# A change to a kernel

A Trainium2 kernel in raw Bass. Each change is traced through the code before it is run; then its result is given, and at the end why.

## The inputs

From the reference program:

~~~python
D_MODEL = 1024
BATCH = 1
SEQ = 128
DEPTH = 2
DEC_BATCH = 1
DEC_SEQ = 256
PAST_LEN = 128
GRID_W = 64
N_MIXERS = 2
N_LAYERS_A = (DEPTH + 1) // 2
N_LAYERS_B = DEPTH // 2
HD_A = 64
H_A = D_MODEL // (2 * HD_A)
H_B = 16
HD_B = D_MODEL // H_B
NA_KH = 8
NA_KW = 16
ROPE_BASE = 10000.0
N_GROUPS = 4
EXP_PER_GROUP = 8
N_EXPERTS = N_GROUPS * EXP_PER_GROUP
TOP_K = 2
D_EXPERT = 512
MOE_BLOCK = 128
Q_BLOCK = 128
LN_EPS = 1e-5
DEEPNORM_ALPHA = (2.0 * DEPTH) ** 0.25
DEEPNORM_BETA = (8.0 * DEPTH) ** -0.25
kernel_name = 'hybrid_diffattn_natten_hmoe_prefix_step'
_drawn_inputs = setup_inputs
def setup_inputs(seed: int = 0) -> dict:
    key = jax.random.key(seed)
    ks = jax.random.split(key, 26)
    f32 = jnp.float32
    D = D_MODEL
    def nrm(k, shape, scale):
        return jax.random.normal(k, shape, f32) * scale
    return {
        'x_prompt': nrm(ks[0], (BATCH, SEQ, D), 1.0),
        'x_sample': nrm(ks[1], (DEC_BATCH, DEC_SEQ, D), 1.0),
        'cache_a_k': nrm(ks[2], (DEC_BATCH, N_LAYERS_A, PAST_LEN, 2 * H_A, HD_A), 1.0),
        'cache_a_v': nrm(ks[3], (DEC_BATCH, N_LAYERS_A, PAST_LEN, H_A, 2 * HD_A), 1.0),
        'cache_b_k': nrm(ks[4], (DEC_BATCH, N_LAYERS_B, PAST_LEN, H_B, HD_B), 1.0),
        'cache_b_v': nrm(ks[5], (DEC_BATCH, N_LAYERS_B, PAST_LEN, H_B, HD_B), 1.0),
        'c': nrm(ks[6], (DEC_BATCH, D), 1.0),
        'c_ctx': nrm(ks[7], (D,), 1.0),
        'w_ada': nrm(ks[8], (DEPTH, D, 6 * D), 0.5 * D ** -0.5),
        'b_ada': nrm(ks[9], (DEPTH, 6 * D), 0.02),
        'ln_g': 1.0 + nrm(ks[10], (DEPTH, 2, D), 0.02),
        'ln_b': nrm(ks[11], (DEPTH, 2, D), 0.02),
        'w_qkv_a': nrm(ks[12], (N_LAYERS_A, D, 3 * D), D ** -0.5),
        'lam_a': nrm(ks[13], (N_LAYERS_A, 4, HD_A), 0.1),
        'subln_a': 1.0 + nrm(ks[14], (N_LAYERS_A, 2 * HD_A), 0.02),
        'w_o_a': nrm(ks[15], (N_LAYERS_A, D, D), DEEPNORM_BETA * D ** -0.5),
        'w_qkv_b': nrm(ks[16], (N_LAYERS_B, D, 3 * D), D ** -0.5),
        'rpb_b': nrm(ks[17], (N_LAYERS_B, H_B, 2 * NA_KH - 1, 2 * NA_KW - 1), 0.02),
        'w_o_b': nrm(ks[18], (N_LAYERS_B, D, D), DEEPNORM_BETA * D ** -0.5),
        'w_rg': nrm(ks[19], (DEPTH, D, N_GROUPS), D ** -0.5),
        'b_rg': nrm(ks[20], (DEPTH, N_GROUPS), 0.01),
        'w_re': nrm(ks[21], (DEPTH, D, N_EXPERTS), D ** -0.5),
        'b_re': nrm(ks[22], (DEPTH, N_EXPERTS), 0.01),
        'w_gate': nrm(ks[23], (DEPTH, N_EXPERTS, D, D_EXPERT), D ** -0.5),
        'w_up': nrm(ks[24], (DEPTH, N_EXPERTS, D, D_EXPERT), D ** -0.5),
        'w_down': nrm(ks[25], (DEPTH, N_EXPERTS, D_EXPERT, D), DEEPNORM_BETA * D_EXPERT ** -0.5),
    }
def setup_inputs(seed=0):
    import zlib
    import numpy as np
    out = dict(_drawn_inputs(seed))
    spreads = {}
    factors = {'cache_b_k': 6.238,
     'cache_b_v': 5.197,
     'lam_a': 8.0,
     'subln_a': 31.501,
     'rpb_b': 200.0,
     'b_rg': 54.463,
     'b_re': 64.0}
    for name, (base, spread) in spreads.items():
        noise = np.random.default_rng([zlib.crc32(name.encode()), seed]).standard_normal(out[name].shape)
        drawn = base * np.exp(spread * noise) if base else spread * noise
        out[name] = jnp.asarray(drawn.astype(out[name].dtype))
    for name, factor in factors.items():
        out[name] = (out[name] * factor).astype(out[name].dtype)
    return out
~~~

## The kernel

This version passes the check below. Parts that the changes do not touch are left out, as marked.

~~~python
from contextlib import ExitStack
import math
import numpy as np
import concourse.bass as bass
from concourse import mybir
P = 128
D = 1024
KD = D // P
NT = 3
LAYERS = 2
HEADS = 16
HD = 64
# ... lines 13 to 20 left out
G = 4
BLK = P // G
FW = DE // G
W = 2 * FW
WD = D // G
NB = (NT * P * TOPK + NE * (BLK - 1)) // BLK
NBX = NB + 2
RING = 6
BASE = (RING, 0, 2 * RING)
# ... lines 30 to 50 left out
NTHR = NT * P // BLK
N_CUM = NE + BUFS
C_ID, C_POS, C_TRI, C_ONE, C_IOTA, C_TOK, C_ROPE, C_WIN, C_BASE, C_LOW, C_THR, C_SPARE, C_SKIP, C_PIECE, C_SEL, C_PAR, C_ZERO = np.cumsum(
# ... lines 54 to 62 left out
def constants():
# ... lines 64 to 66 left out
    c[:, C_POS:C_POS + P] = p[None, :] % BLK
# ... lines 68 to 82 left out
    c[:, C_THR:C_THR + NTHR] = BLK * np.arange(NTHR)[None, :]
# ... lines 84 to 86 left out
    c[:, C_SPARE] = TOPK * NT * P + 1 + p % BLK
    c[:, C_SKIP] = 2.0 * NT * P * (p % BLK)
    c[:, C_PIECE] = p // BLK
    for j in range(G):
        c[j, C_SEL + j * BLK:C_SEL + j * BLK + 2] = 1.0
    return c
def backbone_kernel(nc, x_prompt, x_sample, cache_a_k, cache_a_v, cache_b_k, cache_b_v, c, c_ctx,
# ... lines 94 to 97 left out
    with ctx:
        def sb(name, shape, dt=F32):
            return ctx.enter_context(nc.sbuf_tensor(name, shape, dt))
# ... lines 101 to 103 left out
        def sem(name):
            return ctx.enter_context(nc.semaphore(name))
        def sem2(name):
            return [sem(f"{name}_{l}") for l in range(LAYERS)]
        cst = sb("cst", [P, C_ZERO])
        x = sb("x", [P, NT, D])
        modb = sb("modb", [P, 4, D])
        wr = sb("wr", [P, LAYERS, KD, NG + NE])
        br = sb("br", [P, LAYERS, NG + NE])
        condr = sb("condr", [P, 2, KD])
        cond = sb("cond", [P, KD, BLK])
        modT = sb("modT", [P, 2, 2, KD])
        lnc = sb("lnc", [P, 2, KD])
        nmr = sb("nmr", [P, NT])
        lamb = sb("lamb", [P, 4 * HD])
        lam = sb("lam", [P, 4])
        negm = sb("negm", [P, 2, 2])
        most = sb("most", [P, 4])
        sums = sb("sums", [P, 2, 2, PAIRS])
        sqs = sb("sqs", [P, 2, 4])
        hvar = sb("hvar", [P, 4])
        hrs = sb("hrs", [P, 2, 4])
        htmp = sb("htmp", [P, 4])
        hpol = sb("hpol", [P, 4])
        subc = sb("subc", [P, KD])
        rsum = sb("rsum", [P, 2 * HEADS])
        st = sb("st", [P, 4, 6])
        mv = sb("mv", [P, NT, 2])
        var = sb("var", [P, 8])
        newt = sb("newt", [P, 8])
        rstd = sb("rstd", [P, 8])
        gatew = sb("gatew", [P, 2, NT])
        sloti = sb("sloti", [P, 2 * NT], I32)
        tokf = sb("tokf", [P, NBX + 8])
        gatef = sb("gatef", [P, NBX + 8])
# ... lines 139 to 144 stand in the diff
        qkv, hT, qT, kT, kctx, vctx, o = overlay([
            ("qkv", [P, NT, 3 * D], F32), ("hT", [P, KD, NT * P], F32), ("qT", [P, KD, NT * P], F32),
            ("kT", [P, KD, 4 * P], F32), ("kctx", [P, D], F32), ("vctx", [P, D], F32), ("o", [P, NT, D], F32)])
        sb("large_region", [P, 2 * RING * CH])
        rope, t1 = overlay([("rope", [P, 4, 512], F32), ("t1", [P, D], F32)])
        (btab,) = overlay([("btab", [P, HEADS * BM * GRID_W], F32)])
        yo, xg, place, tokens, xs, gt, _, mst, mbias, sg, hp, hm = overlay([
            ("yo", [P, 2, WD], F32), ("xg", [P, LANES, WD], F32),
            ("place", [P, NT * P], F32), ("tokens", [P, NT * P], F32), ("xs", [P, KD, BLK], F32), ("gt", [P, 2, WD], F32),
            ("small_gap", [P, 3136 - ((LANES + 4) * WD + KD * BLK + 2 * NT * P)], F32), ("mst", [P, 2, 512], F32),
            ("mbias", [G, 2, 512], F32), ("sg", [P, FW], F32), ("hp", [P, FW], F32), ("hm", [P, G, BLK], F32)])
        sb("small_region", [P, 6144])
        hTf = hT[:, :, :].rearrange("p k n -> p (k n)")
        prob = [hTf[:, 768 * i:768 * (i + 1)].rearrange("p (h n) -> p h n", h=2) for i in range(2)]
# ... lines 159 to 164 stand in the diff
        def tile_ps(t):
            return ps_t[:, 1024 * t:1024 * (t + 1)]
        def acc_at(j, t):
            return (j, t * WD) if t < 2 else (4 + j // 2, j % 2 * WD)
        def acc_tile(t):
            if t < 2:
                return ps[:, 0:G, t * WD:(t + 1) * WD]
            return ps[:, G:G + 2, :].rearrange("p b (j w) -> p (b j) w", w=WD)
        ident = cst[:, C_ID:C_ID + P]
        ones = cst[:, C_ONE:C_ONE + P]
        tri = cst[:, C_TRI:C_TRI + P]
        mdram = nc.dram_tensor("mdram", (LAYERS, 2, 6 * D), F32).ap()
        xmod = nc.dram_tensor("xmod", (NT * P, D), F32).ap()
        bpad = nc.dram_tensor("bpad", (2, HEADS * BM, BREP, P), F32).ap()
        ld_small = sem("ld_small")
        ld_x, ld_wr, cond_zero, lnc_ld = sem("ld_x"), sem("ld_wr"), sem("cond_zero"), sem("lnc_ld")
        st_land = [sem(f"st_land{i}") for i in range(RING)]
# ... lines 182 to 188 stand in the diff
        lam_rdy = sem("lam_rdy")
        pad_done, x2_done = sem("pad_done"), sem("x2_done")
        gt_ld, x2_added = sem("gt_ld"), sem("x2_added")
        bias_ld = sem("bias_ld")
        ld_cond = sem("ld_cond")
        out_done = sem("out_done")
        ctx_ld = sem2("ctx_ld")
        h_rdy, hT_ps, hT_rdy = sem2("h_rdy"), sem2("hT_ps"), sem2("hT_rdy")
        qkv_done, qkv_ev = sem2("qkv_done"), sem2("qkv_ev")
        wo_done = sem2("wo_done")
        roped = sem("roped")
# ... lines 200 to 204 left out
        rt_pe, rt_dve, rt_act = sem2("rt_pe"), sem2("rt_dve"), sem("rt_act")
        tab_rdy, tok_rdy, rt_free = sem("tab_rdy"), sem("tok_rdy"), sem("rt_free")
        lg_rdy, sel_rdy, key_rdy, key_ps = sem("lg_rdy"), sem("sel_rdy"), sem("key_rdy"), sem("key_ps")
        moe_land = [[sem(f"moe_land{l}_{i}") for i in range(RING)] for l in range(LAYERS)]
        gu_used, dn_used = sem2("gu_used"), sem2("dn_used")
        idx_rdy = sem2("idx_rdy")
        gath = [[sem(f"gath{l}_{i}") for i in range(LANES)] for l in range(LAYERS)]
        xs_rdy, sg_rdy, hm_rdy = sem2("xs_rdy"), sem2("sg_rdy"), sem2("hm_rdy")
        yo_rdy, y_added, y_third = sem2("yo_rdy"), sem2("y_added"), sem2("y_third")
        pe_steps = sem("pe_steps")
        pool_steps, sp_steps = sem("pool_steps"), sem("sp_steps")
        sq_done, sq_rdy, hn_rdy = sem("sq_done"), sem("sq_rdy"), sem("hn_rdy")
        x_rdy, nmr_rdy = sem2("x_rdy"), sem("nmr_rdy")
        h_last, y_out = sem("h_last"), sem("y_out")
        QKV_A = KD
        WO0 = [QKV_A + 12 + 4 * KD]
        ADA1 = WO0[0] + WO_N
        QKV_B = ADA1 + KD
        WO0.append(QKV_B + 12)
        MOE0 = [QKV_B, WO0[1] + WO_N]
        def qkv_chunk(l, c):
            return QKV_B + c if l else QKV_A + 3 * c + 2 * max(c - 8, 0)
        def ada_chunk(i, k):
# ... lines 228 to 242 stand in the diff
        UNITS = NT * PAIRS
        ADA_BANK = (6, 6, 7, 6, 7, 1)
        def wait_chunk(eng, n):
            eng.wait_ge(st_land[n % RING], 16 * (n // RING + 1))
        def table(eng, col, lo, hi):
            return eng.value_load(tabi[0:1, bass.ds(col, 1)] if not isinstance(col, int) else tabi[0:1, col:col + 1],
                                  min_val=lo, max_val=hi)
        def wait_apart(eng, step, s, value):
            eng.wait_ge(s, value)
            eng.sem_inc(step, 1)
        def taken(l, s, start):
            return (gu_used[l], start * 2 + (s // 2 + 1)) if s < GU else (dn_used[l], start * 2 + (s - GU + 1))
        def read_up(b):
            return b * 2 + 4
        block = ctx.enter_context(nc.Block())
        @block.sync
        def _(sp):
            def load_ada(i, k):
# ... lines 261 to 267 stand in the diff
                    .then_inc(st_land[n % RING], 16)
            for k in range(KD):
                load_ada(0, k)
            for l in range(LAYERS):
                wq = w_qkv[l].rearrange("a (k p) n -> p (a k) n", k=KD)
                for cidx in range(12):
                    n = qkv_chunk(l, cidx)
                    g, ck = cidx // 4, cidx % 4
                    sp.wait_ge(st_free, n + 1)
                    if l and cidx < RING:
                        wait_apart(sp, sp_steps, *taken(0, n % RING, n_all))
                    sp.dma_start(raw[:, n % RING, :].rearrange("p (k n) -> p k n", k=2),
                                 wq[:, 2 * ck:2 * ck + 2, g * D:(g + 1) * D]).then_inc(st_land[n % RING], 16)
# ... lines 281 to 284 left out
                for c in range(WO_N):
                    n = WO0[l] + c
                    sp.wait_ge(st_free, n + 1)
                    sp.dma_start(raw[:, n % RING, :].rearrange("p (k n) -> p k n", k=2),
                                 wo[:, 2 * c:2 * c + 2, :]).then_inc(st_land[n % RING], 16)
# ... lines 290 to 292 left out
                def load(i, e, base, freed):
                    landed = i * 16
                    for s in range(RING):
                        if freed is None:
                            last = MOE0[l] - 1 - (MOE0[l] - 1 - s) % RING if i == 1 else MOE0[l] - 1 - (KD if l == 0 else 0)
                            sp.wait_ge(st_free, RING + last + 1)
# ... lines 299 to 325 left out
                with sp.Fori(BUFS, n_load) as i:
                    load(i, table(sp, T_LIST + i, 0, NE - 1), table(sp, T_BASE + i, 0, 2 * RING),
                         table(sp, T_FREE + i, 0, NB))
                landed = n_load * 16
                for s in range(RING):
                    wait_apart(sp, sp_steps, moe_land[l][s], landed)
                for s in range(RING):
                    sp.sem_inc(moe_land[l][s], 16 * (LEAST - 2))
# ... lines 334 to 339 left out
        def _(pool):
# ... lines 341 to 348 left out
            def rows(l, cnd, vec):
                return mdram[l, cnd:cnd + 1, vec * D:(vec + 1) * D].to_broadcast([P, D])
            def load_mod(l, stage):
                for cnd in range(2):
                    for i, vec in enumerate((3 * stage + 1, 3 * stage)):
                        pool.dma_start(modb[:, 2 * cnd + i, :], rows(l, cnd, vec)).then_inc(mod_ld, 16)
            def load_gates(l):
                for cnd in range(2):
                    pool.dma_start(lnb[:, cnd, :], rows(l, cnd, 2)).then_inc(lnb_ld, 16)
            def load_gate_pieces(l):
                for cnd in range(2):
                    for j in range(G):
                        pool.dma_start(gt[j * BLK:(j + 1) * BLK, cnd, :],
                                       mdram[l, cnd:cnd + 1, 5 * D + j * WD:5 * D + (j + 1) * WD].to_broadcast([BLK, WD]))\
# ... lines 363 to 366 left out
            def chain(ins):
                pool.drain()
                return ins
            for l in range(LAYERS):
                ck, cv = ((cache_a_k, cache_a_v), (cache_b_k, cache_b_v))[l]
                if l == 0:
                    pool.wait_ge(st_free, RING + KD)
                pool.dma_start(kctx[:, :], ck[0, 0].rearrange("t h d -> t (h d)")).then_inc(ctx_ld[l], 16)
# ... lines 375 to 379 left out
                    pool.wait_ge(mblk_saved[1], 96)
                    for hf in range(2):
                        for qh in range(BREP):
                            src = bass.AP(tensor=bpad.tensor, offset=hf * HEADS * BM * BREP * P + 63 - 8 * qh,
                                          ap=[[P - 1, 8], [BREP * P, HEADS * BM], [1, GRID_W]])
                            q0 = 64 * hf + 8 * qh
                            pool.dma_start(btab[q0:q0 + 8, :].rearrange("p (a n) -> p a n", n=GRID_W), src)                                .then_inc(bias_ld, 16)
                nk, nv = ((new_a_k, new_a_v), (new_b_k, new_b_v))[l]
                pool.wait_ge(qkv_ev[l], 6)
                pool.dma_start(nk[0, 0].rearrange("t h d -> t (h d)"), qkv[:, 0, D:2 * D]).then_inc(out_done, 16)
# ... lines 390 to 395 stand in the diff
                def head_norm(q):
                    t, half = q // 2, q % 2
                    s0, ss, r = sums[:, t % 2, 0, 4 * half:4 * half + 4], sqs[:, half, :], hrs[:, half, :]
                    pool.wait_ge(exp_done[l], 4 * q + 4)
                    chain(pool.tensor_scalar(hvar[:, :], s0, EPS, None, ALU.mult))
                    chain(pool.tensor_tensor(hvar[:, :], hvar[:, :], s0, ALU.mult))
                    pool.wait_ge(sq_rdy, q + 1)
                    if q >= 2:
                        pool.wait_ge(o_ev[l], q - 1)
                    chain(pool.tensor_tensor(hvar[:, :], hvar[:, :], ss, ALU.add))
# ... lines 406 to 417 left out
                    pool.sem_inc(hn_rdy, 1)
# ... lines 419 to 429 left out
                load_affine(l, 0, modb)
# ... lines 431 to 433 left out
                def gather(b, lane):
# ... lines 435 to 438 left out
                    pool.indirect_dma_start(out=xg[:, lane, :], out_offset=None,
                                            in_=xmod.rearrange("r (j w) -> (r j) w", j=G),
                                            in_offset=bass.IndirectOffsetOnAxis(ap=at, axis=0),
                                            bounds_check=G * NT * P - 1, oob_is_err=False)\
# ... lines 443 to 453 left out
                load_affine(l, 1, modb)
# ... lines 455 to 469 left out
        def _(act):
            small = 0
            def load(dst, src):
                nonlocal small
# ... lines 474 to 477 left out
            act.dma_start(cst[:, :], consts[:, 0:C_ZERO]).then_inc(ld_x, 16)
# ... lines 479 to 482 left out
            act.activation(cond[:, :, 0:2].rearrange("p k c -> p c k"), condr[:, :, :], ACT.Silu).then_inc(cond_rdy, 1)
# ... lines 484 to 486 left out
            def take_ada(i):
                act.wait_ge(st_free, RING + ada_chunk(i, KD - 1) + 1)
                if i == 2 or i == 5:
                    act.wait_ge(mt_ps, 1 + i // 5)
                if i > 2:
                    act.wait_ge(mblk_saved[i % 2], 32 * ((i - 1) // 2))
                act.activation(mst[:, i % 2, :], ps[:, ADA_BANK[i], :], ACT.Copy).then_inc(mblk_ev, 1)
                if i:
                    act.wait_ge(mblk_ev, i + 1)
                    lo = (i % 3) * CH
                    for c in range(2):
                        act.dma_start(mdram[i // 3, c, lo:lo + CH].rearrange("(j n) -> j n", j=G), mst[c:P:BLK, i % 2, :])\
                            .then_inc(mblk_saved[i % 2], 16)
                if i == 3:
                    for r, w in enumerate((ln_g, ln_b)):
                        act.dma_start(mst[2 + r:2 * BLK:BLK, 1, :], w[0, 1].rearrange("(j n) -> j n", j=2)).then_inc(lnc_ld, 16)
# ... lines 503 to 505 left out
            take_ada(0)
# ... lines 507 to 524 left out
                                   ACT.Copy).then_inc(ready, 1)
            for l in range(LAYERS):
                if l:
                    for t in range(NT):
                        act.wait_ge(hT_ps[l], t + 1)
                        for k in range(KD // 2 if t else KD):
                            take_h(t, k).then_inc(hp_act, 1)
                for g in range(3):
                    for t in range(NT):
                        if t < NT - 1:
                            act.wait_ge(qkv_done[l], 2 * g + t + 1)
# ... lines 536 to 545 stand in the diff
                def exps(u):
                    t = u // PAIRS
                    n = keys[t]
                    e = prob[u % 2]
                    act.wait_ge(negm_rdy[l], u + 1)
                    if u >= 2:
                        act.wait_ge(pT_done[l], u - 1)
                    for h in range(2):
                        ins = act.activation(e[:, h, 0:n], ps[:, 2 * (u % 2) + h, 0:n], ACT.Exp,
                                             bias=negm[:, u % 2, h:h + 1], accum_out=sums[:, t % 2, h, u % PAIRS:u % PAIRS + 1])
                    ins.then_inc(exp_done[l], 1)
# ... lines 557 to 588 left out
                if l == 0:
                    take_ada(5)
# ... lines 591 to 598 left out
                if l == 0:
                    act.wait_ge(nmr_rdy, 1)
                    for t in range(2):
                        act.activation(x[:, t, :].rearrange("p (j w) -> p j w", j=G), acc_tile(t), ACT.Identity,
                                       bias=nmr[:, t:t + 1], scale=rstd[:, t:t + 1])\
                            .then_inc(h_rdy[1], 1)
        @block.tensor
        def _(pe):
            mm = nc.tensor.matmul
            pe.sem_inc(st_free, RING)
            for l in range(LAYERS):
                pe.sem_inc(gu_used[l], 2)
                pe.sem_inc(dn_used[l], 2)
# ... lines 612 to 624 stand in the diff
                             raw[:, n % RING, j * 512:(j + 1) * 512], start=(k == 0), stop=(k == KD - 1))
                ins.then_inc(st_free, 1)
            def by_stride(a, k):
                return a.rearrange("p (c k) -> p k c", k=KD)[:, k, :]
            def by_run(a, k):
                return a[:, k * P:(k + 1) * P]
            def transpose_tiles(src, ready, done, rows=by_stride, tiles=range(NT), least=NT):
                for t in tiles:
                    pe.wait_ge(ready, min(t + 1, least))
                    for k in range(KD):
                        ins = nc.tensor.transpose(tile_ps(t)[:, k * P:(k + 1) * P], rows(src(t), k), ident)
                    ins.then_inc(done, 1)
            def project(lhs, nk, k0, slot, last, tile_done):
                for kk in range(nk):
                    k = k0 + kk
                    for t in range(NT):
                        for hf in range(2):
                            ins = mm(ps[:, 2 * t + hf, :], lhs[:, k, t * P:(t + 1) * P],
                                     raw[:, slot, kk * D + hf * 512:kk * D + (hf + 1) * 512],
# ... lines 644 to 646 left out
                ins.then_inc(st_free, 1)
# ... lines 648 to 658 left out
            pe.wait_ge(mblk_ev, 1)
            turn_mod(0, 7)
            for l in range(LAYERS):
# ... lines 662 to 664 left out
                else:
                    pe.wait_ge(mblk_ev, 6)
                    pe.wait_ge(h_rdy[l], 2)
                    transpose_tiles(lambda t: x[:, t, :], h_rdy[l], hT_ps[l], by_run, range(2))
                    pe.wait_ge(h_last, 1)
                    transpose_tiles(lambda t: x[:, t, :], h_rdy[l], hT_ps[l], by_run, (2,), 2)
                    pe.wait_ge(hp_act, 3 * KD)
                    pe.wait_ge(hp_dve, 2 * KD)
                for g in range(3):
                    if g:
                        pe.wait_ge(qkv_ev[l], 3 * g)
                    for ck in range(4):
                        n = qkv_chunk(l, 4 * g + ck)
# ... lines 678 to 685 stand in the diff
                    pe.wait_ge(roped, 4)
                    pe.wait_ge(mblk_ev, 5)
                pe.wait_ge(qkv_ev[l], 9)
                pe.wait_ge(ctx_ld[l], 32)
                for j in range(PAIRS):
                    bq, bk = 4 + 2 * (j % 2), 5 + 2 * (j % 2)
                    if j >= 2:
                        pe.wait_ge(qT_ev[l], j - 1)
                        pe.wait_ge(kT_ev[l], j - 1)
                    for t in range(NT):
# ... lines 696 to 709 left out
                def scores(u):
# ... lines 711 to 713 left out
                    for h in range(2):
                        ins = mm(ps[:, 2 * (u % 2) + h, 0:keys[t]],
# ... lines 716 to 728 left out
                def attend(u):
# ... lines 730 to 733 left out
                    if l == 0:
                        if u % 4 == 0 and u >= 8:
                            pe.wait_ge(o_ev[l], u // 4 - 1)
                        for i in range(nk):
                            ins = mm(tile_ps(3)[:, lo:lo + P], probT[u % 2][:, 0, i * P:(i + 1) * P], values(t, i, lo, lo + P),
                                     start=(i == 0), stop=(i == nk - 1))
                    else:
                        if u >= 2:
                            pe.wait_ge(o_ev[l], u - 1)
                        for i in range(nk):
                            for h in range(2):
                                ins = mm(ps[HD * h:HD * (h + 1), 6 + u % 2, 0:P], values(t, i, lo + HD * h, lo + HD * (h + 1)),
# ... lines 746 to 756 left out
                if l == 0:
                    pe.wait_ge(mblk_ev, 4)
# ... lines 759 to 765 left out
                def wo_tile(t):
                    for c in range(WO_N):
# ... lines 768 to 770 left out
                        for kk in range(2):
                            k = 2 * c + kk
                            for hf in range(2):
                                ins = mm(ps[:, 2 * t + hf, :], oT[:, k, t * P:(t + 1) * P],
                                         raw[:, n % RING, kk * D + hf * 512:kk * D + (hf + 1) * 512],
                                         start=(k == 0), stop=(k == KD - 1))
                        if t == NT - 1:
                            ins.then_inc(st_free, 1)
# ... lines 779 to 790 left out
                def logits(t):
                    pe.wait_ge(xT_rdy[l], t + 1)
                    for k in range(KD):
                        if t == NT - 1 and k == KD // 2:
                            pe.wait_ge(xT_rdy[l], NT + 1)
                        ins = mm(ps[:, 6 if t else 7, t * w36:(t + 1) * w36], qT[:, k, t * P:(t + 1) * P], wr[:, l, k, :],
# ... lines 797 to 817 left out
                for t in range(NT):
                    mm(ps[0:NE, 5, 0:1], a_all[:, t, :], ones[:, 0:1], start=(t == 0), stop=(t == NT - 1))
                for t in range(NT):
                    ins = mm(ps[0:1, 5, 64:64 + NE], ones[:, 0:1], a_all[:, t, :], start=(t == 0), stop=(t == NT - 1))
                ins.then_inc(rt_pe[l], 1)
                def running(t):
                    for i in range(t + 1):
                        mm(ps[:, 7, t * NE:(t + 1) * NE], tri if i == t else ones, a_all[:, i, :],
# ... lines 826 to 829 left out
                mm(ps[0:NE, 3, P:P + NE], ones[0:1, 0:NE], rt[0:1, 1400:1400 + NE], start=True, stop=True)
                mm(ps[0:NE, 3, P + NE:P + NE + 1], rt[0:1, 1400:1400 + NE], ones[0:1, 0:1], start=True, stop=True)\
# ... lines 832 to 835 left out
                mm(ps[0:NE, 4, 0:2], rt[0:NE, 1440:1440 + NE], rt[0:NE, 600:602], start=True, stop=True)
                mm(ps[:, 6, 256:257], ones[0:NE, :], rt[0:NE, 601:602], start=True, stop=True)
                mm(ps[:, 3, 0:NE], rt[0:NE, 640:768], rt[0:NE, 1440:1440 + NE], start=True, stop=True).then_inc(rt_pe[l], 1)
                waves(7, 8)
                pe.wait_ge(rt_dve[l], 4)
                mm(ps[0:1, 6, T_LIST:T_LIST + NE], cst[0:NE, C_TOK:C_TOK + 1], rt[0:NE, 800:832], start=True, stop=True)
                mm(ps[0:1, 6, T_CUM:T_CUM + N_CUM], rt[0:NE, 600:601], rt[0:NE, 2304:2304 + N_CUM], start=True, stop=True)
                mm(ps[0:1, 6, T_NBLK:T_NBLK + 1], rt[0:NE, 600:601], ones[0:NE, 0:1], start=True, stop=True)\
                    .then_inc(rt_pe[l], 1)
                for i in range(2 * NT):
                    pe.wait_ge(rt_dve[l], 5 + i)
                    ins = mm(ps[:, 7, 64:64 + NBX], rt[:, 2400 + i * P:2400 + (i + 1) * P],
                             rt[:, 3200 + i * NBX:3200 + (i + 1) * NBX], start=(i == 0), stop=(i == 2 * NT - 1))
                ins.then_inc(rt_pe[l], 1)
                if l == 0:
                    pe.wait_ge(mblk_ev, 6)
                pe.wait_ge(yo_rdy[l], 1)
                pe.sem_inc(y_added[l], 1)
                pe.wait_ge(mod_used, l + 1)
                for j in range(G):
                    mm(ps[:, j, :].rearrange("p (t w) -> p t w", t=2), ident, x[:, 0:2, j * WD:(j + 1) * WD],
                       start=True, stop=False)
                for bank in range(G, 2 * NT):
                    mm(ps[:, bank, :], place[:, 0:P], cst[:, 0:512], start=True, stop=False)
                pe.wait_ge(rt_dve[l], 11)
                for i in range(2 * NT):
                    ins = mm(ps[:, 7, 0:NBX], rt[:, 2400 + i * P:2400 + (i + 1) * P],
# ... lines 863 to 869 left out
                def add_block(b, last=False):
                    wait_apart(pe, pe_steps, y_added[l], b + 1)
                    pe.wait_ge(yo_rdy[l], b + 1)
                    for n, step in enumerate((((0, 2), (1, 0), (2, 2), (3, 0)), ((0, 0), (1, 1), (2, 0), (3, 1)),
# ... lines 874 to 876 left out
                        for j, t in step:
                            bank, at = acc_at(j, t)
                            ins = mm(ps[:, bank, at:at + WD], place[j * BLK:(j + 1) * BLK, t * P:(t + 1) * P],
                                     yo[j * BLK:(j + 1) * BLK, min(t, 1), :], start=False,
# ... lines 881 to 884 left out
                def gate_up(b, slot, landed):
                    pe.wait_ge(xs_rdy[l], b + 1)
                    for half in range(2):
# ... lines 888 to 890 left out
                        for kk in range(4):
                            k = 4 * half + kk
                            for j in range(G):
                                ins = mm(ps[j * BLK:(j + 1) * BLK, 6, 0:W].rearrange("p (a f n) -> p a f n", a=2, f=G),
                                         xs[:, k, :],
                                         w[:, :, kk * DE:(kk + 1) * DE].rearrange("p a (f j n) -> p a f j n", f=G, j=G)
                                         [:, :, :, j, :], start=(k == 0), stop=(k == KD - 1))
                        ins.then_inc(gu_used[l], 1)
                def down(b, slot, landed):
                    pe.wait_ge(hm_rdy[l], b + 1)
                    for c in range(2):
                        pe.wait_ge(moe_land[l][GU + c], landed)
                        for q in range(2):
                            for j in range(G):
                                ins = mm(ps[j * BLK:(j + 1) * BLK, 7, 0:WD], hm[:, 2 * c + q, :],
# ... lines 906 to 923 left out
                for bank in range(G, 2 * NT):
                    ins = mm(ps[:, bank, :], ident, x[:, 2, (bank - G) * 512:(bank - G + 1) * 512], start=False, stop=False)
                ins.then_inc(x2_added, 1)
                pe.wait_ge(x2_added, l + 1)
                with pe.Fori(0, n_duo) as duo:
                    for turn in range(2):
                        expert(n_trip * BUFS + duo * 2 + turn, turn)
                add_block(table(pe, T_NALL, 24, NB + LEAST - 2), True)
        @block.vector
        def _(dve):
            v = nc.vector
            def chain(ins):
# ... lines 936 to 941 stand in the diff
                v.tensor_scalar(modT[:, 1, :, :].rearrange("p c (h k) -> p c h k", h=2), mt[:, 1, 0:2], 1.0, None, ALU.add)
                dve.drain()
            def take_h(t, k):
                c = min(t, 1)
                v.tensor_scalar(hT[:, k, t * P:(t + 1) * P], tile_ps(t)[:, k * P:(k + 1) * P], modT[:, 1, c, k:k + 1],
                                modT[:, 0, c, k:k + 1], ALU.mult, ALU.add).then_inc(hp_dve, 1)
            dve.wait_ge(mt_ps, 1)
            take_mod(7)
            dve.sem_inc(mt_rdy, 1)
            for k in range(KD):
# ... lines 952 to 970 left out
            def fold(l, stage):
                dve.wait_ge(lnb_ld, 128 * l + 64)
                dve.wait_ge(mod_ld, 64 * (l + 1))
                for sc in (0, 2):
                    chain(v.scalar_tensor_tensor(t1[:, :], modb[:, sc, :], 1.0, lnb[:, 3, :], ALU.add, ALU.mult))
                    v.tensor_tensor(modb[:, sc + 1, :], t1[:, :], modb[:, sc + 1, :], ALU.add)
                    chain(v.scalar_tensor_tensor(modb[:, sc, :], modb[:, sc, :], 1.0, lnb[:, 2, :], ALU.add, ALU.mult))
            def layer_norm_rows(l):
                dve.wait_ge(lnb_ld, 128 * l + 64)
                for t in range(NT):
# ... lines 981 to 983 left out
                    else:
                        dve.wait_ge(st_free, RING + MOE0[l] - (KD if l == 0 else 0))
# ... lines 986 to 989 left out
                    dve.drain()
# ... lines 991 to 994 left out
                    chain(v.scalar_tensor_tensor(t1[:, :], x[:, t, :], mv[:, t, 0:1], modb[:, sc, :], ALU.subtract, ALU.mult))
                    v.scalar_tensor_tensor(o[:, t, :], t1[:, :], r, modb[:, sc + 1, :], ALU.mult, ALU.add)\
                        .then_inc(xm_rdy[l], 1)
                    dve.drain()
# ... lines 999 to 1001 left out
                dve.sem_inc(mod_used, 1)
# ... lines 1003 to 1012 left out
            def measure(t):
                parts = [ps[:, j, t * WD:(t + 1) * WD] for j in range(G)] if t < 2 else [ps[:, G + i, :] for i in range(2)]
                for i, part in enumerate(parts):
                    v.bn_stats(st[:, i, :], part)
                dve.drain()
                chain(v.bn_aggr(mv[:, t, :], st[:, 0:len(parts), :].rearrange("p a b -> p (a b)")))
            def in_pieces(row):
                return row.rearrange("p (j w) -> p j w", j=G)
            def finish(t):
                chain(v.scalar_tensor_tensor(in_pieces(t1[:, :]), acc_tile(t), mv[:, t, 0:1], in_pieces(modb[:, 2, :]),
                                             ALU.subtract, ALU.mult))
                v.scalar_tensor_tensor(x[:, t, :], t1[:, :], rstd[:, t:t + 1], modb[:, 3, :], ALU.mult, ALU.add)\
                    .then_inc(x_rdy[1], 1)
                dve.drain()
# ... lines 1027 to 1032 stand in the diff
                                .rearrange("p h a b j -> p (h a) b j")
                            tb = C_ROPE + (t - 1) * 64
                            cosb = cst[:, tb:tb + 32].unsqueeze(1).to_broadcast([P, HEADS, 32])\
                                .rearrange("p h (a j) -> p h a j", a=2)
                            sinb = cst[:, tb + 32:tb + 64].unsqueeze(1).to_broadcast([P, HEADS, 32])\
                                .rearrange("p h (a j) -> p h a j", a=2)
                            x1, x2 = (hv[:, :, b, :].rearrange("p (h a) j -> p h a j", a=2) for b in range(2))
                            tmp = [rope[:, i, :].rearrange("p (h a j) -> p h a j", h=HEADS, a=2) for i in range(4)]
                            v.tensor_tensor(tmp[0], x1, cosb, ALU.mult)
                            v.tensor_tensor(tmp[1], x2, sinb, ALU.mult)
                            v.tensor_tensor(tmp[2], x2, cosb, ALU.mult)
                            chain(v.tensor_tensor(tmp[3], x1, sinb, ALU.mult))
# ... lines 1045 to 1050 stand in the diff
                        part = btab[:, f * 512:(f + 1) * 512].rearrange("p (a n) -> p a n", n=GRID_W)
                        v.tensor_tensor(part, part, cst[:, C_WIN:C_WIN + GRID_W].unsqueeze(1).to_broadcast([P, 8, GRID_W]),
                                        ALU.add)
                    dve.drain()
                for j in range(PAIRS):
                    dve.wait_ge(qk_ps[l], 2 * j + 2)
                    v.tensor_copy(kT[:, j, :], ps[:, 5 + 2 * (j % 2), :]).then_inc(kT_ev[l], 1)
                def maxima(u):
                    t, j = u // PAIRS, u % PAIRS
                    n = keys[t]
                    sc = ps[:, 2 * (u % 2):2 * (u % 2) + 2, :]
# ... lines 1062 to 1071 left out
                    dve.drain()
# ... lines 1073 to 1086 left out
                def take_o(q):
# ... lines 1088 to 1099 left out
                    dve.drain()
                    dve.sem_inc(o_ev[l], 1)
                    if half:
                        dve.sem_inc(o_rdy[l], 1)
# ... lines 1104 to 1150 left out
                for t in range(NT):
                    v.tensor_scalar(tokens[:, t * P:(t + 1) * P], cst[:, C_IOTA:C_IOTA + P], float(t * P), None, ALU.add)
# ... lines 1153 to 1155 left out
                dve.drain()
                dve.sem_inc(yo_rdy[l], 1)
# ... lines 1158 to 1164 left out
                iota = cst[:, C_IOTA:C_IOTA + P]
# ... lines 1166 to 1169 left out
                def first_max(vals, n, mx, one):
                    tmp = col(288, NT * n).rearrange("p (t n) -> p t n", t=NT)
                    low = cst[:, C_LOW:C_LOW + n].unsqueeze(1).to_broadcast([P, NT, n])
# ... lines 1173 to 1226 left out
                chain(v.tensor_scalar(rt[0:NE, 608:608 + NTHR], cst[0:NE, C_THR:C_THR + NTHR], cnt, None, ALU.is_lt))
                chain(v.tensor_reduce(rt[0:NE, 600:601], rt[0:NE, 608:608 + NTHR], AX, ALU.add))
                v.tensor_copy(rt[0:NE, 601:602], rt[0:NE, 608:609])
                v.tensor_scalar(rt[0:NE, 640:768], cst[0:NE, C_ONE:C_ONE + P], rt[0:NE, 600:601], None, ALU.mult)
# ... lines 1231 to 1233 left out
                dve.sem_inc(rt_dve[l], 1)
# ... lines 1235 to 1246 left out
                dve.drain()
                dve.sem_inc(rt_dve[l], 1)
                sp_ = col(928, 96).rearrange("p (t e) -> p t e", t=NT)
                chain(v.tensor_copy(sp_, ps[:, 7, 0:96].rearrange("p (t e) -> p t e", t=NT)))
                chain(v.tensor_scalar(col(768, NE), ps[:, 3, 0:NE], float(BLK), None, ALU.mult))
# ... lines 1252 to 1257 left out
                v.tensor_single_scalar(si[:, 0:6], sloti[:, :], BLK.bit_length() - 1, op=ALU.arith_shift_right)
                chain(v.tensor_single_scalar(si[:, 6:12], sloti[:, :], BLK - 1, op=ALU.bitwise_and))
# ... lines 1260 to 1262 left out
                for k in range(TOPK):
                    v.tensor_scalar(rowf.rearrange("p (t k) -> p t k", k=TOPK)[:, :, k], cst[:, C_TOK:C_TOK + NT],
                                    1.0 + k * NT * P, None, ALU.add)
                dve.drain()
                for i in range(2 * NT):
                    v.tensor_scalar(col(2400 + i * P, P), cst[:, C_POS:C_POS + P], sf[:, 6 + i:7 + i], None, ALU.is_equal)
# ... lines 1269 to 1277 left out
                chain(v.scalar_tensor_tensor(tok, empty, cst[:, C_SKIP:C_SKIP + 1], tokf[:, 0:NBX], ALU.mult, ALU.add))
                chain(v.tensor_scalar(tok, tok, 0.0, float(G), ALU.max, ALU.mult))
                v.tensor_scalar(toki[:, 0:NBX], tok, cst[:, C_PIECE:C_PIECE + 1], None, ALU.add).then_inc(tok_rdy, 1)
                v.scalar_tensor_tensor(a_slot, a_slot, 0.0, col(1700, 2 * NT).unsqueeze(2).to_broadcast([P, 2 * NT, NBX]),
                                       ALU.is_gt, ALU.mult).then_inc(rt_dve[l], 1)
                count, third, rest, spare, more, turned = (one_row(a, 1) for a in range(2045, 2051))
                di = one_row(2044, 1).bitcast(I32)
                dummies, cum, paired, tail = (one_row(a, N_CUM) for a in (1500, 1600, 1640, 1680))
                chain(v.tensor_scalar(count, ps[0:1, 6, 256:257], float(LEAST), None, ALU.max))
                chain(v.tensor_scalar(di, count, 43.0, None, ALU.mult))
                v.tensor_tensor(spare, count, ps[0:1, 6, 256:257], ALU.subtract)
# ... lines 1289 to 1291 left out
                chain(v.scalar_tensor_tensor(rest, third, -float(BUFS), count, ALU.mult, ALU.add))
# ... lines 1293 to 1302 left out
                chain(v.tensor_scalar(paired, cst[0:1, C_PAR:C_PAR + N_CUM], rest, float(BASE[0]), ALU.is_equal, ALU.mult))
                chain(v.tensor_tensor(paired, paired, cst[0:1, C_BASE:C_BASE + N_CUM], ALU.subtract))
                chain(v.tensor_tensor(paired, paired, tail, ALU.mult))
                v.tensor_tensor(tabi[:, T_BASE:T_TRIO], paired, cst[0:1, C_BASE:C_BASE + N_CUM], ALU.add)
# ... lines 1307 to 1315 left out
                dve.drain()
                dve.sem_inc(tab_rdy, 1)
# ... lines 1318 to 1325 left out
                dve.drain()
                dve.sem_inc(rt_free, 1)
# ... lines 1328 to 1344 left out
                def body(b, lane, lanes, turn):
                    hidden(b)
                    take_x(b + 1, (lane + 1) % lanes, turn + (lane + 1) // lanes)
                    if isinstance(b, int) and b == 0:
                        dve.wait_ge(gt_ld, 32 * G * (l + 1))
# ... lines 1350 to 1353 left out
                for lane in range(LANES):
                    body(lane, lane, LANES, 0)
                    if lane == 0:
                        dve.wait_ge(lnb_ld, 128 * l + 96)
                        chain(centre_rows(NT - 1, modb))
                    if lane == 1:
                        spread_rows(NT - 1, modb).then_inc(x2_done, 1)
                        dve.drain()
# ... lines 1362 to 1370 left out
                dve.drain()
                dve.sem_inc(xs_rdy[l], LEAST - 3)
                dve.sem_inc(hm_rdy[l], LEAST - 2)
                dve.wait_ge(y_added[l], n_blk + 2)
                chain(v.memset(place[:, :], 0.0))
                dve.sem_inc(yo_rdy[l], LEAST - 2)
# ... lines 1377 to 1379 left out
                if l == 0:
# ... lines 1381 to 1392 left out
                    for t in range(NT):
                        scale_rows(t, modb)
                        dve.sem_inc(x_rdy[l], 1)
# ... lines 1396 to 1425 left out
~~~

## The check

Each version is built for the chip and then run in the instruction-level simulator with its race detector on. The run must end, and the outputs must be finite and agree with the reference within bounds. A version can fail by a data race, a semaphore race, a deadlock, NaN or inf, wrong values, a read of memory that it has not written, or a refusal by the build. The simulator fills memory that was never written with NaN and refuses most reads of bytes that still belong to an earlier tile.

## Change 1, to the kernel above

~~~diff
--- before.py
+++ after.py
@@ -139,6 +139,7 @@
         toki = sb("toki", [P, NBX + 8], I32)
         idx = sb("idx", [P, LANES], I32)
         tabi = sb("tabi", [1, T_N], I32)
+        one_col = sb("one_col", [P, 2, BLK])
         (ring,) = overlay([("ring", [P, BUFS * RING, CH], F32)])
         raw = ring[:, 0:RING, :]
         sb("raw_region", [P, RING * CH])
@@ -159,6 +160,7 @@
         probT = [hTf[:, 768 * (2 + i):768 * (3 + i)].rearrange("p (h n) -> p h n", h=2) for i in range(2)]
         oT = qT
         lnb = kT[:, :, :].rearrange("p k n -> p (k n)").rearrange("p (v d) -> p v d", v=4)
+        acc = modb[:, :, :].rearrange("p (c v) d -> p c (v d)", c=2)
         rt = kT[:, :, :].rearrange("p k n -> p (k n)")
         ps_t = ctx.enter_context(nc.psum_tensor("ps", [P, 8 * 512], F32))
         ps = ps_t[:, :].rearrange("p (b n) -> p b n", b=8)
@@ -182,7 +184,7 @@
         st_free = sem("st_free")
         cond_rdy = sem("cond_rdy")
         mt_ps, mt_rdy, hp_act, hp_dve = sem("mt_ps"), sem("mt_rdy"), sem("hp_act"), sem("hp_dve")
-        mbias_ld = sem("mbias_ld")
+        mbias_ld, ada_dve = sem("mbias_ld"), sem("ada_dve")
         mblk_saved = [sem(f"mblk_saved{i}") for i in range(2)]
         mblk_ev = sem("mblk_ev")
         mod_ld, mod_used, lnb_ld = sem("mod_ld"), sem("mod_used"), sem("lnb_ld")
@@ -228,15 +230,16 @@
             if i == 0:
                 return k
             if i < 3:
-                a = (i - 1) * KD + k
-                return qkv_chunk(0, a // 2) + 1 + a % 2
+                return qkv_chunk(0, k) + i
             if i < 5:
-                a = (i - 3) * KD + k
-                return qkv_chunk(0, 8 + a // 4) + 1 + a % 4
+                return qkv_chunk(0, 8 + k // 2) + 1 + 2 * (i - 3) + k % 2
             return ADA1 + k
         def waves_of(c):
-            first, count = (2 * c, 2) if c < 8 else (4 * c - 16, 4)
-            return [(1 + a // KD, a % KD) for a in range(first, first + count)]
+            if c < 8:
+                return [(1, c), (2, c)]
+            return [(i, 2 * (c - 8) + a) for i in (3, 4) for a in range(2)]
+        SUMMED = [(2, k) for k in range(KD)] + [(4, k) for k in range(2, KD)]
+        MBIAS = (16, 48, 48, 80, 80, 96)
         w_qkv, w_o = [w_qkv_a, w_qkv_b], [w_o_a, w_o_b]
         keys = [P, 3 * P, 3 * P]
         key0 = [0, P, P]
@@ -261,7 +264,7 @@
                 n = ada_chunk(i, k)
                 lo = (i % 3) * CH
                 sp.wait_ge(st_free, n + 1)
-                if k == 0:
+                if k == (2 if 0 < i < 5 else 0):
                     sp.dma_start(mbias[:, i % 2, :], b_ada[i // 3, lo:lo + CH].rearrange("(j n) -> j n", j=G))\
                         .then_inc(mbias_ld, 16)
                 sp.dma_start(raw[:, n % RING, :], w_ada[i // 3].rearrange("(p k) n -> p k n", k=KD)[:, k, lo:lo + CH])\
@@ -390,6 +393,7 @@
                 pool.wait_ge(qkv_ev[l], 9)
                 pool.dma_start(nv[0, 0].rearrange("t h d -> t (h d)"), qkv[:, 0, 2 * D:3 * D]).then_inc(out_done, 16)
                 if l == 0:
+                    pool.wait_ge(st_free, RING + ada_chunk(4, KD - 1) + 1)
                     pool.wait_ge(mblk_saved[0], 32)
                     pool.wait_ge(mblk_saved[1], 32)
                 load_mod(l, 1)
@@ -536,10 +540,9 @@
                         else:
                             act.wait_ge(st_free, RING + qkv_chunk(l, 4 * g + 3) + 1)
                         act.activation(qkv[:, t, g * D:(g + 1) * D], tile_ps(t), ACT.Copy).then_inc(qkv_ev[l], 1)
-                    if l == 0:
-                        take_ada(1 + g)
-                    if l == 0 and g == 2:
-                        take_ada(4)
+                    if l == 0 and g:
+                        take_ada(2 * g - 1)
+                        take_ada(2 * g)
                 for j in range(PAIRS):
                     act.wait_ge(qk_ps[l], 2 * j + 1)
                     act.activation(qT[:, j, :], ps[:, 4 + 2 * (j % 2), 0:NT * P], ACT.Copy, scale=SCALE).then_inc(qT_ev[l], 1)
@@ -612,13 +615,28 @@
             pe.wait_ge(cond_rdy, 1)
             lo, hi, after = (pe.alloc_register(n) for n in ("block_lo", "block_hi", "block_after"))
             def ada_wave(i, k):
-                if k == 2:
-                    pe.wait_ge(mbias_ld, 16 * (i + 1))
+                n = ada_chunk(i, k)
+                if (i, k) in SUMMED:
+                    pe.wait_ge(ada_dve, SUMMED.index((i, k)) + 1)
+                    if k < KD - 1:
+                        pe.sem_inc(st_free, 1)
+                        return
+                    for c in range(2):
+                        for j in range(G):
+                            mm(ps[j * BLK:(j + 1) * BLK, ADA_BANK[i], :], one_col[:, c, :], acc[:, c, j * 512:(j + 1) * 512],
+                               start=(i == 2 and c == 0), stop=False)
+                    pe.wait_ge(mbias_ld, MBIAS[i])
+                    for j in range(G):
+                        ins = mm(ps[j * BLK:(j + 1) * BLK, ADA_BANK[i], :], cst[0:G, C_SEL + j * BLK:C_SEL + (j + 1) * BLK],
+                                 mbias[:, i % 2, :], start=False, stop=True)
+                    ins.then_inc(st_free, 1)
+                    return
+                if k == (KD - 1 if i else 2):
+                    pe.wait_ge(mbias_ld, MBIAS[i])
                 if k == KD - 1:
                     for j in range(G):
                         mm(ps[j * BLK:(j + 1) * BLK, ADA_BANK[i], :], cst[0:G, C_SEL + j * BLK:C_SEL + (j + 1) * BLK],
                            mbias[:, i % 2, :], start=False, stop=False)
-                n = ada_chunk(i, k)
                 wait_chunk(pe, n)
                 for j in range(G):
                     ins = mm(ps[j * BLK:(j + 1) * BLK, ADA_BANK[i], :], cond[:, k, :],
@@ -678,8 +696,8 @@
                         wait_chunk(pe, n)
                         project(hT, 2, 2 * ck, n % RING, ck == 3, qkv_done[l])
                         if l == 0:
-                            if g == 2 and ck in (0, 2):
-                                pe.wait_ge(mblk_ev, 2 + ck // 2)
+                            if g == 2 and ck == 0:
+                                pe.wait_ge(mblk_ev, 3)
                             for i, kk in waves_of(4 * g + ck):
                                 ada_wave(i, kk)
                 if l == 0:
@@ -936,6 +954,20 @@
                 dve.drain()
                 return ins
             v.memset(cond[:, :, :], 0.0).then_inc(cond_zero, 1)
+            chain(v.memset(one_col[:, :, :], 0.0))
+            for cnd in range(2):
+                v.memset(one_col[:, cnd, cnd:cnd + 1], 1.0)
+            def add_ada(i, k):
+                n = ada_chunk(i, k)
+                wait_chunk(dve, n)
+                for cnd in range(2):
+                    w, by, to = raw[:, n % RING, :], cond[:, k, cnd:cnd + 1], acc[:, cnd, :]
+                    if k == (0 if i == 2 else 2):
+                        ins = v.tensor_scalar(to, w, by, None, ALU.mult)
+                    else:
+                        ins = v.scalar_tensor_tensor(to, w, by, to, ALU.mult, ALU.add)
+                ins.then_inc(ada_dve, 1)
+                dve.drain()
             def take_mod(bank):
                 mt = ps[:, bank, :].rearrange("p (k v h c) -> p v c h k", k=4, v=2, h=2)
                 v.tensor_copy(modT[:, 0, :, :].rearrange("p c (h k) -> p c h k", h=2), mt[:, 0, 0:2])
@@ -1027,6 +1059,8 @@
             for l in range(LAYERS):
                 if l == 0:
                     for g in range(2):
+                        for a in range(4 * g, 4 * g + 4):
+                            add_ada(2, a)
                         dve.wait_ge(qkv_ev[l], 3 * (g + 1))
                         for t in range(1, NT):
                             hv = qkv[:, t, g * D:(g + 1) * D].rearrange("p (h a b j) -> p h a b j", a=2, b=2, j=16)\
@@ -1045,6 +1079,9 @@
                             v.tensor_tensor(x1, tmp[0], tmp[1], ALU.subtract)
                             v.tensor_tensor(x2, tmp[2], tmp[3], ALU.add).then_inc(roped, 1)
                             dve.drain()
+                    dve.wait_ge(st_free, RING + ada_chunk(2, KD - 1) + 1)
+                    for a in range(2, KD):
+                        add_ada(4, a)
                 else:
                     dve.wait_ge(bias_ld, 32 * BREP)
                     for f in range(12):
~~~

### Trace

1. Hunks in order.
   - `one_col` is allocated, 2*32*4 = 256 B per partition.
   - `acc` views `modb` as [P, 2, 2048].
   - Semaphore `ada_dve` is new.
   - `ada_chunk` and `waves_of` are renumbered. `SUMMED` (14 entries) and `MBIAS` are added.
   - Bias loads for i = 1..4 move to k == 2.
   - Pool waits on `st_free` before `load_mod(0, 1)`.
   - ACT regroups `take_ada` after g = 1 and g = 2.
   - PE's `ada_wave` gets a branch that either does `pe.sem_inc(st_free, 1)` or sums `acc` by matmul. Its `mblk_ev` wait becomes 3.
   - DVE gets the `one_col` memsets, `add_ada`, and its calls around rope.

2. Chunk numbers. `qkv_chunk(0, c)` is 8 + 3c for c <= 8, so c = 0 gives 8, with (1,0) at 9 and (2,0) at 10. c = 7 gives 29, 30, 31. c = 8 gives 32, with (3,0) 33, (3,1) 34, (4,0) 35, (4,1) 36. c = 11 gives 47, with 48, 49 for i = 3 and 50, 51 for i = 4. `WO0[0]` is 8+12+32 = 52. The wave order equals the chunk order with no gap. The loop that loads the waves is left out.

3. The sum. `add_ada(2, k)` writes at k == 0 with `tensor_scalar`, then accumulates. For i = 4 the first is k == 2. One pass covers k = 0..7, the other 2..7, while (4,0) and (4,1) stay on PE in bank 7. At k = 7, `one_col[:, c, :]` has ones in column c only, so row c of each quadrant receives the partition sum. `start=(i == 2 and c == 0)` opens each quadrant once, since the four j write different quadrants. The i = 4 matmuls add to the earlier partial sum. The values agree with the old sum.

4. Are `one_col`, `cond` and `acc` ordered for their readers? `one_col` is written before any `add_ada`, and PE reads it after `ada_dve` >= 8, behind several DVE drains. DVE reads `cond` after `dve.wait_ge(mt_ps, 1)`, which follows PE's `cond_rdy` wait. `acc` is rewritten for i = 4 only after `st_free` >= 6+31+1 = 38, the completion of the last i = 2 matmul; no later `sem_inc` can fill that count, because the next one (chunk 40) needs `ada_dve` >= 9. Pool waits for 6+51+1 = 58 before the DMA into `modb`; chunk 51 and those after it release by matmul, so 58 stands for all of 0..51. These are closed.

5. Biases. Slot 0 for i = 2 is loaded at chunk 16, after `st_free` >= 17, so eleven releases have passed; its old content was last read at chunk 7. Slot 1 for i = 3 is loaded at chunk 38 after 33 releases; its reader was chunk 30. Slot 0 for i = 4 is loaded at chunk 40 after 35 releases; its reader was chunk 31. Waits of 48 and 80 demand both loads of a pair, so order within the pair does not matter.

6. Does anything cycle? At c = 0 PE needs `ada_dve` >= 1. DVE needs chunk 10 landed, and SP needs `st_free` >= 11, five releases, which exist. For g = 1, DVE finishes rope of g = 0 after `qkv_ev` >= 3, which ACT supplies before g = 1; then 4..7 follow. `mblk_ev` >= 3 at c = 8 needs `take_ada(2)`, placed after the g = 1 copies, and its chunk 31 is done by then. For i = 3 and 4 the `mblk_saved` waits of 32 are met by the i = 1 and i = 2 stores. No cycle appears.

7. Is the raw slot safe for a DVE-read chunk? DVE increments `ada_dve` on its second op, PE waits for it, then releases. That direction is ordered. What about the release against PE's own earlier releases? Each `ins.then_inc(st_free, 1)` fires when a matmul completes. The new one is `pe.sem_inc(st_free, 1)`, with no instruction attached, after a wait on DVE alone.

8. The Trainium skill's PSUM page says the sequencer waits only for prior instructions to be dispatched, so a standalone increment can fire while the matmul is in flight; it names an increment on the producer, or on a drain, as the safe forms. No PE drain stands before this line. The printed DVE code does put `dve.drain()` before many of its `sem_inc` calls.

9. Run c = 3: chunk 17 is `project`, 18 is (1,3), 19 is (2,3). PE dispatches the projection and four wave matmuls, then meets `ada_dve` >= 4. DVE waits only for chunk 19 to land, and SP loads 19 at `st_free` >= 20, so DVE may already be finished. The increment for 19 may then arrive before those for 17 or 18.

10. Who is misled? ACT's copy of tile 2 at g = 0 waits for `st_free` >= 6+17+1 = 24. Releases 0..16 plus the one for 19 make 6+17+1 = 24 as well, with chunk 17 still accumulating into banks 4 and 5. SP's load of chunk 24 waits for 25; releases 0..17 plus 19 give 25, while matmuls of chunk 18 still read slot 0. Near the end, `take_ada(3)` waits for 6+49+1 = 56. Releases 0..48 plus chunk 50's `sem_inc` give 56 while the last (3,7) matmuls write bank 6.

11. Could the DVE wait order these? `ada_dve` depends on `st_land` of the chunk, whose load depends on the chunk six earlier. For 19 that reaches 13, not 17 or 18. No printed line orders PE's matmul completion before the bare increment.

12. Remaining places. `scalar_tensor_tensor` with an fp32 [P, 1] scalar and SBUF operands all starting at partition 0 is legal, and `one_col` is fully written. The total space cannot be formed, but growth is 256 B.

13. Weighing: arithmetic, banks, biases and progress hold. The weak point is a counting semaphore whose releases come both from matmul completion and from the PE sequencer, unordered with each other. One wait value can be met by different increments; the data overlaps of step 10 follow from it. A semaphore race is the forecast first failure. The doubt is whether the simulator treats a bare PE increment as following earlier matmuls, in which case the version would run clean.

Verdict before the run: it fails with a semaphore race (chance of passing: 40 in 100).

### Result

The version failed with a semaphore race.

~~~text
SemaphoreRace: SP (I-82) waits for semaphore $111 st_free >= 15, which can be met by PE (I-2170) (incremented it to 15) and also by PE (I-2177) (incremented it to 17): on hardware the wait may pass after either.
~~~

## Trying a fix

Step 7 found this fault. SP (I-82) waits for 15 before loading chunk 14; PE (I-2170) is chunk 8's matmul release, PE (I-2177) the bare `pe.sem_inc(st_free, 1)` for chunk 10. Every earlier release must precede that increment; one wait covers all thirteen.

~~~diff
--- before.py
+++ after.py
@@ -620,4 +620,5 @@
                     pe.wait_ge(ada_dve, SUMMED.index((i, k)) + 1)
                     if k < KD - 1:
+                        pe.wait_ge(st_free, RING + n)
                         pe.sem_inc(st_free, 1)
                         return
~~~

Before chunk n's bare increment, `RING + n` counts the opening six and releases 0 to n - 1. The increment then follows every release that an earlier wait counts, and later matmul releases follow it in PE order. PE waits only on its own earlier work, so no cycle arises, and no count or space changes. The remaining risk is a second fault, in left-out uses of `modb` or of the PSUM banks. Chance of passing: 83 in 100.

The patched version passed the check.

The run confirms that ordering each bare increment after PE's earlier releases clears the race, and no second fault appeared; the patched version was not run on a chip. It cures the fault: the wait supplies the missing completion. The try's "all thirteen" is false: seven chunks of i = 2 and five of i = 4 make twelve. Given up is PE's dispatch of later work while matmuls before these twelve points are unfinished.

## Why change 1 failed

The rule that decides the case is on the Trainium skill's PSUM page: a sequencer instruction waits only for earlier ones to be dispatched, not completed. Before the change, each wave's release was `ins.then_inc(st_free, 1)` on a matmul, and matmuls complete in program order.

A chip could be harmed: chunk 14 uses slot 2, which chunk 8's projection may still be reading. Not run.

The trace in hindsight. Steps 7 to 11 decided it, and they hold.

The example in step 9 uses the group at c = 3, whereas the message reports the first such group, at c = 0, with the same pattern: projection, a matmul wave, then a bare release.

The result settles the doubt in step 13: the checker does not take a bare PE increment as following earlier matmuls. The data overlaps of step 10 appear in no message. The patched version passed, so the check found no second fault behind this one; that bears out the conclusion of step 6 that nothing cycles. Step 2 left an omitted loop unjudged.

To carry over. When an engine's release of a counting semaphore becomes a bare `sem_inc`, check whether releases by its earlier instructions, such as matmuls on PE, are still pending. If they are, a wait that counts them but not the `sem_inc` can be met without them, unless the `sem_inc` is ordered after that wait or after the releases it counts.
